# A change to a kernel

A Trainium2 kernel in raw Bass. Each change is traced through the code before it is run; then its result is given, and at the end why.

## The inputs

From the reference program:

~~~python
D_MODEL = 2048
BATCH = 1
SEQ = 256
DEPTH = 1
GRID_W = 64
CTX_LEN = 256
HEAD_DIM = 128
N_Q_HEADS = 16
N_KV_HEADS = 4
Q_PER_KV = N_Q_HEADS // N_KV_HEADS
ATTN_WIDTH = N_Q_HEADS * HEAD_DIM
KV_WIDTH = N_KV_HEADS * HEAD_DIM
N_FOURIER_GROUPS = 4
FOURIER_GROUP_DIM = 256
FOURIER_WIDTH = N_FOURIER_GROUPS * FOURIER_GROUP_DIM
N_BRANCHES = 2
Q_END = ATTN_WIDTH
K_END = Q_END + KV_WIDTH
V_END = K_END + KV_WIDTH
F_END = V_END + FOURIER_WIDTH
IN_WIDTH = F_END + N_BRANCHES * D_MODEL
D_FF = 4 * D_MODEL
N_MOD = 6
Q_BLOCK = 128
ROPE_THETA = 10000.0
ROPE_AXIS_PAIRS = HEAD_DIM // 4
EPS = 1e-6
kernel_name = 'hybrid_gqa_fnet_adaln_prefix_block'
_drawn_inputs = setup_inputs
def setup_inputs(seed: int = 0) -> dict:
    key = jax.random.key(seed)
    ks = jax.random.split(key, 17)
    def nrm(k, shape, scale):
        return jax.random.normal(k, shape, dtype=jnp.float32) * scale
    return {
        'x': nrm(ks[0], (BATCH, SEQ, D_MODEL), 1.0),
        'c': nrm(ks[1], (BATCH, D_MODEL), 1.0),
        'ctx': nrm(ks[2], (BATCH, CTX_LEN, D_MODEL), 1.0),
        'c_ctx': nrm(ks[3], (D_MODEL,), 1.0),
        'w_ada': nrm(ks[4], (DEPTH, D_MODEL, N_MOD * D_MODEL), 0.5 * D_MODEL ** -0.5),
        'b_ada': nrm(ks[5], (DEPTH, N_MOD * D_MODEL), 0.02),
        'norm1_g': 1.0 + nrm(ks[6], (DEPTH, D_MODEL), 0.02),
        'w_in': nrm(ks[7], (DEPTH, D_MODEL, IN_WIDTH), D_MODEL ** -0.5),
        'q_norm_g': 1.0 + nrm(ks[8], (DEPTH, HEAD_DIM), 0.02),
        'k_norm_g': 1.0 + nrm(ks[9], (DEPTH, HEAD_DIM), 0.02),
        'w_attn_o': nrm(ks[10], (DEPTH, ATTN_WIDTH, D_MODEL), ATTN_WIDTH ** -0.5),
        'w_fourier': nrm(ks[11], (DEPTH, FOURIER_WIDTH, D_MODEL), FOURIER_WIDTH ** -0.5),
        'w_out': nrm(ks[12], (DEPTH, D_MODEL, D_MODEL), D_MODEL ** -0.5),
        'norm2_g': 1.0 + nrm(ks[13], (DEPTH, D_MODEL), 0.02),
        'w1': nrm(ks[14], (DEPTH, D_MODEL, D_FF), D_MODEL ** -0.5),
        'w2': nrm(ks[15], (DEPTH, D_FF, D_MODEL), D_FF ** -0.5),
        'final_norm_g': 1.0 + nrm(ks[16], (D_MODEL,), 0.02),
    }
def setup_inputs(seed=0):
    import zlib
    import numpy as np
    out = dict(_drawn_inputs(seed))
    spreads = {}
    factors = {'ctx': 6.324,
     'norm1_g': 8.0,
     'q_norm_g': 8.0,
     'k_norm_g': 8.0,
     'norm2_g': 5.904,
     'final_norm_g': 2.914}
    for name, (base, spread) in spreads.items():
        noise = np.random.default_rng([zlib.crc32(name.encode()), seed]).standard_normal(out[name].shape)
        drawn = base * np.exp(spread * noise) if base else spread * noise
        out[name] = jnp.asarray(drawn.astype(out[name].dtype))
    for name, factor in factors.items():
        out[name] = (out[name] * factor).astype(out[name].dtype)
    return out
~~~

## The kernel

This version passes the check below. Parts that the changes do not touch are left out, as marked.

~~~python
from contextlib import ExitStack
import numpy as np
import concourse.bass as bass
from concourse import mybir
F32 = mybir.dt.float32
F32R = mybir.dt.float32r
ALU = mybir.AluOpType
ACT = mybir.ActivationFunctionType
AX = mybir.AxisListType
P = 128
D = 2048
T = 256
TB = T // P
KT = D // P
HD = 128
NH = 16
NKV = 4
QPK = NH // NKV
DFF = 4 * D
FW = 1024
FG = 256
NE = FG // 2 + 1
NO = FG // 2 - 1
NC = 1024
HC = 512
EPS = 1e-6
SCALE = HD ** -0.5
K0, V0, FO0, GA0, GF0 = 2048, 2560, 3072, 4096, 6144
RAW = 8
SPL = 4
AHEAD = 2
AHEAD_MODS = 2
GROUPS = 4
CHUNKS = [("K", 8), ("V", 8), ("F", 16), ("Q0", 16), ("Q1", 16), ("GA0", 16), ("GA1", 16),
          ("GF0", 16), ("GF1", 16), ("A0", 16), ("B0", 8), ("A1", 16), ("B1", 8), ("O0", 16), ("O1", 16)]
CI = {name: i for i, (name, _) in enumerate(CHUNKS)}
MODS = [kind + str(q) for q in range(4) for kind in "SC"]
TWO_BLOCKS = ["K", "V"] + MODS
MOD_BANK = {"S": 4, "C": 7}
K_AMONG = {("S1", 6), ("C1", 2), ("S2", 6), ("C2", 2), ("S3", 6)}
K_LEAD = 3
# ... lines 42 to 48 left out
MODS_END = len(TILES)
for _name, _n in CHUNKS:
    TILES += [(_name, k) for k in range(_k if _name == "K" else 0, _n)]
LAST = {name: m for m, (name, _) in enumerate(TILES)}
FIRST = {name: TILES.index((name, 0)) for name in LAST}
# ... lines 54 to 58 left out
SPLITS = [m for m, (name, _) in enumerate(TILES) if name not in MODS]
NTH = {m: n for n, m in enumerate(SPLITS)}
SLOT_OF = {m: n % SPL for m, n in NTH.items()}
BEFORE = {m: SPLITS[n - SPL] if n >= SPL else None for m, n in NTH.items()}
# ... lines 63 to 72 left out
ADA_COLS = [6, 7, 8, 9, 4, 5, 10, 11]
FETCH = [m for m, (name, _) in enumerate(TILES[:MODS_END]) if name in MODS]
# ... lines 75 to 80 left out
STREAM = []
ADA_AT = {}
ADA_END = {}
# ... lines 84 to 96 left out
STREAM_AT = {("M", m): i for i, (kind, m, _) in enumerate(STREAM) if kind == "M"}
K_TILES = dict(CHUNKS)["K"]
K_AT = [TILES.index(("K", k)) for k in range(K_TILES)]
MODULATE = {K_AT[k] - 2: k for k in range(5)} | {K_AT[k]: k for k in (5, 6, 7)}
X_IN = {n: n for n in range(4)}
SQX = {4 + 2 * n: n for n in range(4)}
XN = {11 + n: n for n in range(4)}
TAB_K = 44
MOD_COLS = {LAST[name] + (3 if name != MODS[-1] else 0): p for p, name in enumerate(MODS)}
MOD_ADD = {LAST[name] + 5: p for p, name in enumerate(MODS[:-1])}
XTR = {14 + 2 * n: (("x", "c")[n % 2], n // 2) for n in range(16)}
FOUR1 = {FIRST["Q0"] + 1 + d: d for d in range(8)}
FOUR2 = {FIRST["Q0"] + 9 + g: g for g in range(4)}
FOUR_LO = {FIRST["Q0"] + 10 + g: g for g in range(4)}
KTR = {FIRST["V"] + 6 + t: t for t in range(4)}
SQ_Q = {FIRST["Q0"] + 16 + g: (0, g) for g in range(4)} | {FIRST["Q1"] + 17 + 2 * g: (1, g) for g in range(4)}
ROPE_Q = {FIRST["Q0"] + 17 + g: (0, g) for g in range(4)} | {FIRST["Q1"] + 19 + 2 * g: (1, g) for g in range(4)}
QTR = {FIRST["Q0"] + 19 + g: (0, g) for g in range(4)} | {FIRST["Q1"] + 21 + 2 * g: (1, g) for g in range(4)}
UNITS = NH * TB
SLOT0 = FIRST["Q1"] + 8
SLOTS = {SLOT0 + 2 * u: u for u in range(UNITS + 3)}
OH = {SLOT0 + 2 * UNITS + 1 + g: g for g in range(4)}
OL = {SLOT0 + 2 * (UNITS + 2) + g: g for g in range(4)}
MTR = {FIRST["B0"] + 10 + g: (0, g) for g in range(4)} | {FIRST["O0"] + 1 + g: (1, g) for g in range(4)}
ROWS_FIRST = (0, 2, 1, 3)
LAST_BANKS = (0, 2, 4, 6, 1, 3, 5, 7)
POOL_ADDS = (1, 3, 5)
XS_NOW = 3
G1_LOAD, G2_LOAD = FIRST["Q0"] + 24, FIRST["A0"] + 4
X_LOAD = {FIRST["B1"] + 4 + 4 * i: i for i in range(4)}
ADA_SUM = {m + 1: (jc, 0) for m, jc in ADA_END.items() if jc < 6} | {m + 6: (jc, 1) for m, jc in ADA_END.items() if jc in (4, 5)}
GATE2 = [("ada", jc, half) for jc in (6, 7) for half in range(2)]
MISC = [("vec", 0)]
for _m in range(M1):
    if _m in MOD_COLS:
# ... lines 132 to 147 left out
MISC_AT, _uses = {}, {4: 0, 5: 0, 6: 0, 7: 0}
# ... lines 149 to 156 left out
    else:
        _b = (5, 6, 7)[_turn % 3]
        _turn += 1
    MISC_AT[_key] = (_b, _uses[_b])
    _uses[_b] += 1
HI = [("f", g) for g in range(4)] + [("o", g) for g in range(4)]
HI += [("m", k) for k in MTR.values()] + [("xs", k) for k in range(KT)]
HI_AT = {key: i + 1 for i, key in enumerate(HI)}
def block_program(nc, x, c, ctx_, c_ctx, w_ada, b_ada, norm1_g, w_in, q_norm_g, k_norm_g,
                  w_attn_o, w_fourier, w_out, norm2_g, w1, w2, final_norm_g,
                  identity, pairs, dft, rope_c, rope_s, out):
    with ExitStack() as stack:
        base = (nc.sbuf_base + 63) // 64 * 64
# ... lines 170 to 176 left out
        def place(name, shape, dt, region, skip=0):
            return nc.alloc_sbuf_tensor_at(name, shape, dt, offset=where[region] + skip)
        def little(name, shape, dt=F32):
            t = nc.alloc_sbuf_tensor_at(name, shape, dt, offset=small[0])
            n = 4
            for d in shape[1:]:
                n *= d
            small[0] += (n + 31) // 32 * 32
            return t
# ... lines 186 to 196 left out
        h2T = [place(f"h2T{i}", [P, KT, T], F32R, "h", i * 16384) for i in range(2)]
# ... lines 198 to 221 left out
        x1 = place("x1", [P, TB, D], F32, "kv")
        scr = place("scr", [P, 4, HC], F32, "f")
        junk_1 = place("junk_1", [P, 4, HC], F32, "f", 8192)
        xs = place("xs", [P, TB, D], F32, "x")
        hs = place("hs", [P, TB, NC], F32, "f")
        hmod2 = place("hmod2", [P, 2, 2, T], F32, "f", 8192)
# ... lines 228 to 244 left out
        mods2 = little("mods2", [P, 2, KT])
        gain2 = little("gain2", [P, KT])
# ... lines 247 to 252 left out
        ss1 = little("ss1", [P, TB, 4])
        ss2 = little("ss2", [P, TB, 4])
        msum = little("msum", [P, 16])
        msum2 = little("msum2", [P, 4])
        half_neg = little("half_neg", [P, 16])
# ... lines 258 to 262 left out
        rs1 = little("rs1", [P, TB])
        rs2 = little("rs2", [P, TB])
# ... lines 265 to 269 left out
        bank = [stack.enter_context(nc.psum_tensor(f"bank{i}", [P, HC], F32)) for i in range(8)]
        def hi_slot(m):
            return wh[:, SLOT_OF[m], :]
        def lo_slot(m):
            return wl[:, SLOT_OF[m], :]
        def wait_x2(eng, i):
            n = sum(j <= i for j in POOL_ADDS)
            if i in POOL_ADDS:
                eng.wait_ge(x2_pool, n)
            else:
                eng.wait_ge(x2_ready, i + 1 - n)
        def last_part(t_all, b):
            n, half, t = b // 4, b // 2 % 2, b % 2
            return t_all[:, t, n * NC + half * HC:n * NC + (half + 1) * HC]
        def sem(name):
            return stack.enter_context(nc.semaphore(name))
# ... lines 286 to 298 left out
        dve_step = sem("dve_step")
# ... lines 300 to 303 left out
        rstd_ready = sem("rstd_ready")
# ... lines 305 to 315 left out
        misc_free = {b: sem(f"misc_free{b}") for b in (5, 6, 7)}
# ... lines 317 to 324 left out
        hi_done = sem("hi_done")
# ... lines 326 to 332 left out
        o_ready = sem("o_ready")
        ol_done = sem("ol_done")
        mid_done = sem("mid_done")
        x1_ready = sem("x1_ready")
        sq1_ready = sem("sq1_ready")
        xs_ready = sem("xs_ready")
        hT_full = sem("hT_full")
        hid_ready = sem("hid_ready")
        hs_hi = sem("hs_hi")
        hs_lo = sem("hs_lo")
        z_full = sem("z_full")
        gz_ready = sem("gz_ready")
        x2_ready = sem("x2_ready")
        x2_pool = sem("x2_pool")
        sq2_ready = sem("sq2_ready")
        res_ready = sem("res_ready")
        block = stack.enter_context(nc.Block())
        def misc_wait_full(eng, key):
            b, n = MISC_AT[key]
            eng.wait_ge(misc_full[b], n + 1)
            return bank[b]
        def misc_wait_freed(eng, key):
            b, n = MISC_AT[key]
            eng.wait_ge(misc_free[b], n + 1)
        def wait_bank(eng, ci, last, b):
            if b < 3:
                eng.wait_ge(bank_full, 3 * ci + b + 1)
            else:
                eng.wait_ge(gemm_done, last + 1)
        @block.sync
        def _(sp):
            def slot_free(s):
                if s < RAW:
                    return
                kind, a, k = STREAM[s - RAW]
                if kind == "M" and TILES[a][0] in MODS:
                    sp.wait_ge(gemm_done, a + 1)
                elif kind == "M":
                    sp.wait_ge(wl_done, NTH[a] + 1)
                else:
                    sp.wait_ge(mac_step, a * KT + k + 1)
# ... lines 374 to 409 left out
            def load_w1(i, k):
                s = S1 + k
                if isinstance(i, int) and i == 0 and k < RAW:
                    slot_free(s)
                else:
                    sp.wait_ge(wl_done, i * KT + (W1 + k - RAW + 1))
                sp.dma_start(raw[:, s % RAW, :], w1[k * P:(k + 1) * P, bass.ts(i, NC)])\
                    .then_inc(raw_full[s % RAW], 16)
# ... lines 418 to 437 left out
        def _(pool):
            nc.gpsimd.memset(ones[:], 1.0).then_inc(const_set, 1)
            nc.gpsimd.memset(cc32[:], 0.0).then_inc(const_set, 1)
            nc.gpsimd.memset(half_neg[:], -0.5).then_inc(const_set, 1)
            pool.wait_ge(const_set, 3)
            steps = [0]
            def then(ins):
                steps[0] += 1
                ins.then_inc(pool_step, 1)
                pool.wait_ge(pool_step, steps[0])
            def rstd(result, total, mean, width, n):
                then(nc.gpsimd.tensor_scalar(mean, total, 1.0 / width, EPS, ALU.mult, ALU.add))
                return nc.gpsimd.tensor_tensor(result, mean, half_neg[:, 0:n], ALU.pow)
            pool.wait_ge(sqx_ready, 4)
            rstd(rsx[:], ssx[:], msum[:, 0:4], D, 4).then_inc(rstd_ready, 1)
            pool.wait_ge(sqk_ready, 16)
            pool.wait_ge(rstd_ready, 1)
            rstd(rsk[:], ssk[:], msum[:], HD, 16).then_inc(rstd_ready, 1)
            for ch in range(2):
                pool.wait_ge(sqq_ready, 16 * (ch + 1))
                pool.wait_ge(rstd_ready, 2 + ch)
                then(rstd(rsq[:, ch, :], ssq[:, ch, :], msum[:], HD, 16))
                then(nc.gpsimd.tensor_scalar(qs[:, ch, :], rsq[:, ch, :], SCALE, None, ALU.mult))
                nc.gpsimd.tensor_scalar(nqs[:, ch, :], qs[:, ch, :], -1.0, None, ALU.mult).then_inc(rstd_ready, 1)
            for parts, result, seen, before, n in ((ss1, rs1, sq1_ready, (6, 8), 4), (ss2, rs2, sq2_ready, (4, 8), 6)):
                for t in range(TB):
                    for i in (POOL_ADDS if parts is ss2 else ()):
                        if i // 4 == t:
                            pool.wait_ge(gz_ready, POOL_ADDS.index(i) + 1)
                            b = LAST_BANKS[i]
                            nc.gpsimd.tensor_tensor(last_part(x1, b), last_part(x1, b), scr2[:, b, :], ALU.add)\
                                .then_inc(x2_pool, 1)
                    pool.wait_ge(seen, before[t])
                    pool.wait_ge(rstd_ready, n + t)
                    then(nc.gpsimd.tensor_tensor(parts[:, t, 0:2], parts[:, t, 0:2], parts[:, t, 2:4], ALU.add))
                    then(nc.gpsimd.tensor_tensor(msum2[:, 0:1], parts[:, t, 0:1], parts[:, t, 1:2], ALU.add))
                    rstd(result[:, t:t + 1], msum2[:, 0:1], msum2[:, 1:2], D, 1).then_inc(rstd_ready, 1)
        @block.scalar
        def _(act):
            act.dma_start(ident[:], identity).then_inc(ident_in, 16)
            act.dma_start(pair_sum[:], pairs).then_inc(ident_in, 16)
            act.dma_start(rows[0:16, :], c.rearrange("(r n) -> r n", n=P)).then_inc(vec_in, 16)
            act.dma_start(rows[16:32, :], c_ctx.rearrange("(r n) -> r n", n=P)).then_inc(vec_in, 16)
# ... lines 481 to 483 left out
            act.dma_start(rows[96:128, :], b_ada[3 * D:5 * D].rearrange("(r n) -> r n", n=P)).then_inc(vec_in, 16)
            b0 = misc_wait_full(act, ("vec", 0))
            nc.scalar.activation(cols[:], b0[:, 0:P], ACT.Copy).then_inc(misc_free[MISC_AT["vec", 0][0]], 1)
            misc_wait_freed(act, ("vec", 0))
            nc.scalar.activation(th[:], cols[:, 0:2 * KT].rearrange("p (v k) -> p v k", v=2), ACT.Tanh, scale=0.5)\
                .then_inc(tanh_ready, 1)
            def split_hi(slot_wait, s, slot, n_raw):
                act.wait_ge(raw_full[s % RAW], n_raw)
                if slot_wait is not None:
                    act.wait_ge(gemm_done, slot_wait)
                nc.scalar.activation(slot, raw[:, s % RAW, :], ACT.Copy).then_inc(wh_done, 1)
            def modulate_hi(k):
                for vv, dst in enumerate((hT, cT)):
                    n = 2 * k + vv
                    act.wait_ge(h_tmp, 2 * n + 2)
                    nc.scalar.activation(dst[0][:, 2 * k:2 * k + 2, :], hmod[:, vv, :, :], ACT.Copy).then_inc(h_hi, 1)
            def evacuate(name, func, dest, **kw):
                for b in range(4):
                    wait_bank(act, CI[name], LAST[name], b)
                    nc.scalar.activation(dest(b), bank[b][:], func, **kw).then_inc(bank_free, 1)
            def cut(t, col):
                return lambda b: t[:, b % 2, col + b // 2 * HC:col + (b // 2 + 1) * HC]
            def squares(src, junk, total, seen, n):
                for h in range(4):
                    if n + h:
                        act.wait_ge(seen, n + h)
                    nc.scalar.activation(junk(h), src(h), ACT.Square, accum_out=total(h)).then_inc(seen, 1)
            def post(m):
                name, k = TILES[m]
# ... lines 513 to 625 left out
                for ch in range(2):
                    if m == LAST[f"GA{ch}"]:
                        if ch == 0:
                            misc_wait_full(act, ("q", (1, 3)))
                        evacuate(f"GA{ch}", ACT.Tanh, cut(gateA, ch * NC), scale=0.5)
                    if m == LAST[f"GF{ch}"]:
                        evacuate(f"GF{ch}", ACT.Tanh, cut(gateF, ch * NC), scale=0.5)
                if m in OH:
# ... lines 634 to 636 left out
                    nc.scalar.activation(oS[0][:, 4 * g:4 * g + 4, :], oT[:, 4 * g:4 * g + 4, :], ACT.Copy)\
                        .then_inc(hi_done, 1)
                if m in MTR:
                    ch, g = MTR[m]
                    b = misc_wait_full(act, ("m", (ch, g)))
                    f = 8 * ch + 2 * g
                    nc.scalar.activation(mT[0][:, f:f + 2, :].rearrange("p f t -> p (f t)"), b[:], ACT.Copy, scale=0.5)\
                        .then_inc(hi_done, 1)
                for ch in range(2):
                    if m == LAST[f"O{ch}"]:
                        for i, b in enumerate(ROWS_FIRST if ch else range(4)):
                            n = 4 * ch + i
                            act.wait_ge(x1_ready, n + 1)
                            if n:
                                act.wait_ge(sq1_ready, n)
                            nc.scalar.activation(junk_1[:, b, :], cut(x1, ch * NC)(b), ACT.Square,
                                                 accum_out=ss1[:, b % 2, 2 * ch + b // 2:2 * ch + b // 2 + 1])\
                                .then_inc(sq1_ready, 1)
                            for key in {1: GATE2[:1], 2: GATE2[1:2], 3: GATE2[2:]}.get(i, []) if ch else []:
                                _, jc, half = key
                                bank_g = misc_wait_full(act, key)
                                nc.scalar.activation(acc[:, jc % 2, half * HC:(half + 1) * HC], bank_g[:], ACT.Copy)\
                                    .then_inc(misc_free[MISC_AT[key][0]], 1)
            def modulate2_hi(g):
                b = misc_wait_full(act, ("xs", g))
                for j in range(2):
                    f = 2 * g + j
                    nc.scalar.activation(h2T[0][:, f, :], b[:, j * T:(j + 1) * T], ACT.Identity,
                                         bias=mods2[:, 0, f:f + 1], scale=gain2[:, f:f + 1]).then_inc(hi_done, 1)
            for m, (name, k) in enumerate(TILES):
                s = STREAM_AT["M", m]
                if name not in MODS:
                    split_hi(None if BEFORE[m] is None else BEFORE[m] + 1, s, hi_slot(m), 16 * (s // RAW + 1))
                for before in POSTS.get(m, []):
                    post(before)
                if m in MODULATE:
                    modulate_hi(MODULATE[m])
            def hi_1(i, k):
                s = S1 + k
                split_hi(i * KT + (M1 + k - SPL + 1), s, wh[:, k % SPL, :], i * (16 * KT // RAW) + 16 * (s // RAW + 1))
            def hidden(i, g):
                act.wait_ge(hT_full, i * 4 + (g + 1))
                nc.scalar.activation(hid[:, bass.ds(i * 8 + 2 * g, 2), :], bank[4 + g][:].rearrange("p (f t) -> p f t", f=2),
                                     ACT.Square).then_inc(hid_ready, 1)
# ... lines 681 to 694 left out
            def hi_2(g, j):
                s = S1 + j
                if j % 4 == 0:
                    q = j // 4
                    if not (isinstance(g, int) and g == 0):
                        act.wait_ge(gemm_done, g * 8 + (M2 + j - 4))
                    nc.scalar.activation(hidS[0][:, q, :, :], hid[:, bass.ds(g * 4 + 2 * q, 2), :], ACT.Copy)\
                        .then_inc(hs_hi, 1)
                split_hi(g * 8 + (M2 + j - SPL + 1), s, wh[:, j % SPL, :],
                         g * (16 * 8 // RAW) + 16 * ((s + (M2 - M1)) // RAW + 1))
            for j in range(8):
                hi_2(0, j)
                if j == 1:
                    for g in range(4):
                        hidden(N1 - 1, g)
            with nc.scalar.Fori(1, N2 // 8) as g:
                for j in range(8):
                    hi_2(g, j)
            for i, b in enumerate(LAST_BANKS):
                n, half, t = b // 4, b // 2 % 2, b % 2
                wait_x2(act, i)
                if i:
                    act.wait_ge(sq2_ready, i)
                nc.scalar.activation(junk_2[:, b, :], x1[:, t, n * NC + half * HC:n * NC + (half + 1) * HC], ACT.Square,
                                     accum_out=ss2[:, t, 2 * n + half:2 * n + half + 1]).then_inc(sq2_ready, 1)
        @block.vector
        def _(dve):
            steps = [0]
            def then(ins):
                steps[0] += 1
                ins.then_inc(dve_step, 1)
                dve.wait_ge(dve_step, steps[0])
            dve.wait_ge(tanh_ready, 1)
            then(nc.vector.tensor_scalar(th[:], th[:], 1.0, 0.5, ALU.add, ALU.mult))
            nc.vector.tensor_tensor(cc[:].rearrange("p k v -> p v k"), th[:],
                                    cols[:, 0:2 * KT].rearrange("p (v k) -> p v k", v=2), ALU.mult).then_inc(cc_ready, 1)
            dve.wait_ge(const_set, 3)
            dve.wait_ge(cc_ready, 1)
            nc.vector.tensor_copy(cc32[:, :, 0:2], cc[:]).then_inc(cc_ready, 1)
            def rope_tables(which):
                pair = gq[:, which, :].rearrange("p (j two) -> p j two", two=2)
                for t in range(TB):
                    then(nc.vector.tensor_tensor(tabC[:, t, :], ropeC[:, t, :], gq[:, which, :], ALU.mult))
                    s_in = ropeS[:, t, :].rearrange("p (j two) -> p j two", two=2)
                    s_out = tabS[:, t, :].rearrange("p (j two) -> p j two", two=2)
                    for e in range(2):
                        then(nc.vector.tensor_tensor(s_out[:, :, e], s_in[:, :, e], pair[:, :, 1 - e], ALU.mult))
            def mod_columns(p):
                quarter, kind = divmod(p, 2)
                b = misc_wait_full(dve, ("mod", p))
                f = slice(4 * quarter, 4 * quarter + 4)
                bias = cols[:, 64 + 16 * kind + 4 * quarter:68 + 16 * kind + 4 * quarter]
                mine = b[:, 0:8].rearrange("p (f v) -> p f v", v=2)
                for vv in range(2):
                    ins = nc.vector.tensor_tensor(mods[:, kind, f, vv], mine[:, :, vv], bias, ALU.add)
                    if vv == 0:
                        then(ins)
                ins.then_inc(misc_free[MISC_AT["mod", p][0]], 1)
                if kind == 1:
                    misc_wait_freed(dve, ("mod", p))
                    for vv in range(2):
                        g = cols[:, 32 + 4 * quarter:36 + 4 * quarter]
# ... lines 757 to 760 left out
            def modulate(k):
# ... lines 762 to 764 left out
                for vv, src in enumerate((xhT, chT)):
                    misc_wait_freed(dve, (("x", "c")[vv], k))
                    for j in range(2):
                        f = 2 * k + j
                        nc.vector.tensor_scalar(hmod[:, vv, j, :], src[:, f, :], gain1[:, f, vv:vv + 1],
                                                mods[:, 0, f, vv:vv + 1], ALU.mult, ALU.add).then_inc(h_tmp, 1)
                for vv, dst in enumerate((hT, cT)):
                    n = 2 * k + vv
# ... lines 773 to 776 left out
            def split_lo(n_wh, s, hi, lo):
                dve.wait_ge(wh_done, n_wh)
                nc.vector.tensor_tensor(lo, raw[:, s % RAW, :], hi.bitcast(F32), ALU.subtract)\
                    .then_inc(wl_done, 1)
# ... lines 781 to 796 left out
            def rotate(src, dst, t, n):
                c_b = tabC[:, t, :].unsqueeze(1).to_broadcast([P, n, HD])
                s_b = tabS[:, t, :].rearrange("p (j two) -> p j two", two=2)
                s4 = src.rearrange("p (h j two) -> p h j two", h=n, two=2)
                d4 = dst.rearrange("p (h j two) -> p h j two", h=n, two=2)
                for e in range(2):
                    then(nc.vector.tensor_tensor(d4[:, :, :, e], s4[:, :, :, 1 - e],
                                                 s_b[:, :, e].unsqueeze(1).to_broadcast([P, n, HD // 2]), ALU.mult))
                s3 = src.rearrange("p (h d) -> p h d", h=n)
                then(nc.vector.tensor_tensor(s3, s3, c_b, ALU.mult))
                return nc.vector.tensor_tensor(dst, dst, src, ALU.add)
            def cut(t, col):
                return lambda b: t[:, b % 2, col + b // 2 * HC:col + (b // 2 + 1) * HC]
            def post(m):
# ... lines 811 to 878 left out
                if m in SLOTS:
                    u = SLOTS[m]
                    if u < UNITS:
# ... lines 882 to 884 left out
                        then(nc.vector.tensor_reduce(mx[:, u:u + 1], bank[4][:], AX.X, ALU.max))
                        dve.wait_ge(rstd_ready, 3 + h // 8)
                        nc.vector.tensor_tensor(nb[:, u:u + 1], mx[:, u:u + 1], nqs[:, h // 8, col:col + 1], ALU.mult)\
                            .then_inc(nb_ready, 1)
# ... lines 889 to 894 left out
                if m in OL:
                    g = OL[m]
                    dve.wait_ge(pv_done, UNITS)
                    dve.wait_ge(hi_done, HI_AT["o", g])
                    nc.vector.tensor_tensor(oS[1][:, 4 * g:4 * g + 4, :], oT[:, 4 * g:4 * g + 4, :],
                                            oS[0][:, 4 * g:4 * g + 4, :].bitcast(F32), ALU.subtract).then_inc(ol_done, 1)
                for ch in range(2):
                    if m == LAST[f"A{ch}"]:
# ... lines 903 to 908 left out
                    if m == LAST[f"B{ch}"]:
# ... lines 910 to 914 left out
                        for b in range(4):
                            dve.wait_ge(bank_free, 4 * CI[f"B{ch}"] + b + 1)
                            part = cut(gateA, ch * NC)(b)
                            nc.vector.tensor_tensor(part, part, cut(gateF, ch * NC)(b), ALU.add).then_inc(mid_done, 1)
                    if m == LAST[f"O{ch}"]:
                        dve.wait_ge(xr_in, 16 * 4)
                        for i, b in enumerate(ROWS_FIRST if ch else range(4)):
# ... lines 922 to 928 left out
                            part = cut(x1, ch * NC)(b)
                            nc.vector.tensor_tensor(part, part, scr[:, i, :], ALU.add).then_inc(x1_ready, 1)
                if m in MTR:
                    ch, g = MTR[m]
                    b = misc_wait_full(dve, ("m", (ch, g)))
                    dve.wait_ge(hi_done, HI_AT["m", (ch, g)])
                    f = 8 * ch + 2 * g
                    nc.vector.scalar_tensor_tensor(mT[1][:, f:f + 2, :].rearrange("p f t -> p (f t)"), b[:], 0.5,
                                                   mT[0][:, f:f + 2, :].rearrange("p f t -> p (f t)").bitcast(F32),
                                                   ALU.mult, ALU.subtract)\
                        .then_inc(misc_free[MISC_AT["m", (ch, g)][0]], 1)
            def modulate2_lo(g):
                b = misc_wait_full(dve, ("xs", g))
                dve.wait_ge(hi_done, HI_AT["xs", 2 * g + 1])
                if g >= 2:
                    misc_wait_freed(dve, ("xs", g - 2))
                for j in range(2):
                    f = 2 * g + j
                    then(nc.vector.tensor_scalar(hmod2[:, g % 2, j, :], b[:, j * T:(j + 1) * T], gain2[:, f:f + 1],
                                                 mods2[:, 0, f:f + 1], ALU.mult, ALU.add))
                nc.vector.tensor_tensor(h2T[1][:, 2 * g:2 * g + 2, :], hmod2[:, g % 2, :, :],
                                        h2T[0][:, 2 * g:2 * g + 2, :].bitcast(F32), ALU.subtract)\
                    .then_inc(misc_free[MISC_AT["xs", g][0]], 1)
            for m, (name, k) in enumerate(TILES):
                if name not in MODS:
                    split_lo(NTH[m] + 1, STREAM_AT["M", m], hi_slot(m), lo_slot(m))
                if m in MOD_ADD:
                    mod_columns(MOD_ADD[m])
                if m in MODULATE:
# ... lines 958 to 964 left out
            def lo_1(i, k):
                split_lo(i * KT + (W1 + k + 1), S1 + k, wh[:, k % SPL, :], wl[:, k % SPL, :])
            def relu(i):
                for b in range(4):
                    if b < 3:
                        dve.wait_ge(bank_full, i * 3 + (3 * CI1 + b + 1))
                    else:
                        dve.wait_ge(gemm_done, i * KT + (M1 + KT))
                    if b == 0:
                        if not (isinstance(i, int) and i == 0):
                            dve.wait_ge(hT_full, i * 4)
                    nc.vector.tensor_scalar(hs[:, b % 2, b // 2 * HC:(b // 2 + 1) * HC], bank[b][:], 0.0, None, ALU.max)\
                        .then_inc(bank_free, 1)
            for k in range(KT):
                lo_1(0, k)
                if k < AHEAD:
                    post(M1 - AHEAD + k)
                if k == AHEAD - 1:
                    for t in range(TB):
                        dve.wait_ge(rstd_ready, 5 + t)
                        for half in range(2):
                            nc.vector.tensor_scalar(xs[:, t, half * NC:(half + 1) * NC], x1[:, t, half * NC:(half + 1) * NC],
                                                    rs1[:, t:t + 1], None, ALU.mult).then_inc(xs_ready, 1)
                    dve.wait_ge(g_done, 2)
                    for g in range(XS_NOW):
                        modulate2_lo(g)
                if AHEAD <= k and XS_NOW + k - AHEAD < 8:
                    modulate2_lo(XS_NOW + k - AHEAD)
                if k in (10, 12):
                    half = (k - 10) // 2
                    dve.wait_ge(g2_in, 16)
                    for key in GATE2[2 * half:2 * half + 2]:
                        misc_wait_freed(dve, key)
                    part = g2row[:, half * NC:(half + 1) * NC]
                    then(nc.vector.tensor_tensor(part, part, acc[:, half, :], ALU.add))
# ... lines 1000 to 1004 left out
            def lo_2(g, j):
                if j % 4 == 0:
                    q = j // 4
                    dve.wait_ge(hs_hi, g * 2 + (q + 1))
                    nc.vector.tensor_tensor(hidS[1][:, q, :, :], hid[:, bass.ds(g * 4 + 2 * q, 2), :],
                                            hidS[0][:, q, :, :].bitcast(F32), ALU.subtract).then_inc(hs_lo, 1)
                split_lo(g * 8 + (W2 + j + 1), S1 + j, wh[:, j % SPL, :], wl[:, j % SPL, :])
            for j in range(8):
# ... lines 1013 to 1018 left out
            for i, b in enumerate(LAST_BANKS):
# ... lines 1020 to 1025 left out
                then(ins)
                nc.vector.tensor_tensor(last_part(x1, b), last_part(x1, b), scr2[:, b, :], ALU.add).then_inc(x2_ready, 1)
            dve.wait_ge(fg_in, 16)
            wait_x2(dve, 7)
            for t in range(TB):
                dve.wait_ge(rstd_ready, 7 + t)
                wait_x2(dve, POOL_ADDS[-1])
                for half in range(2):
                    part = slice(half * NC, (half + 1) * NC)
                    nc.vector.scalar_tensor_tensor(res[:, t, part], x1[:, t, part], rs2[:, t:t + 1], fgrow[:, part],
                                                   ALU.mult, ALU.mult).then_inc(res_ready, 1)
        @block.tensor
        def _(pe):
            def misc_take(key):
                b, n = MISC_AT[key]
                if n:
                    pe.wait_ge(misc_free[b], n)
                return bank[b], misc_full[b]
            def products(b, terms, start, stop):
                for j, (a_hi, a_lo, w_hi, w_lo) in enumerate(terms):
                    first, last = start and j == 0, stop and j == len(terms) - 1
                    nc.tensor.matmul(bank[b][:], a_hi, w_hi, start=first, stop=False)
                    nc.tensor.matmul(bank[b][:], a_hi, w_lo, start=False, stop=False)
                    ins = nc.tensor.matmul(bank[b][:], a_lo, w_hi, start=False, stop=last)
                return ins
            def tile_products(a, k, slot, banks, start, stop, free=None):
                for n, b in enumerate(banks):
                    half, t = n // 2, n % 2
                    if free is not None:
                        pe.wait_ge(bank_free, free + n)
                    w = slice(half * HC, (half + 1) * HC)
                    cols_t = slice(t * P, (t + 1) * P)
                    ins = products(b, [(a[0][:, k, cols_t], a[1][:, k, cols_t], wh[:, slot, w], wl[:, slot, w])], start, stop)
                    if n == 3:
                        ins.then_inc(gemm_done, 1)
                    elif stop:
                        ins.then_inc(bank_full, 1)
# ... lines 1063 to 1068 left out
            def token_transposes(key, src, f0):
                b, full = misc_take(key)
                for n in range(4):
                    f, t = f0 + n // 2, n % 2
                    ins = nc.tensor.transpose(b[:, n * P:(n + 1) * P], src[:, t, f * P:(f + 1) * P], ident[:])
                ins.then_inc(full, 1)
# ... lines 1075 to 1180 left out
            for m, (name, k) in enumerate(TILES):
# ... lines 1182 to 1213 left out
                else:
# ... lines 1215 to 1217 left out
                    if name == "B0" and k == 0:
                        for g in range(4):
                            misc_wait_freed(pe, ("four2", g))
                    if name[0] == "O" and k % 2 == 0 and name == "O0":
                        misc_wait_freed(pe, ("m", divmod(k // 2, 4)))
                    if m == M1 - 2:
                        continue
# ... lines 1225 to 1230 left out
                                ins.then_inc(bank_full, 1)
                        ins.then_inc(gemm_done, 2)
                    else:
                        tile_products(a, k, m % SPL, range(4), k == 0, last, 4 * CI[name] - 3 if k == 0 else None)
                hook(m)
            def xs_transposes(g):
                pe.wait_ge(xs_ready, 3 if g < 4 else 4)
                token_transposes(("xs", g), xs, 2 * g)
            pe.wait_ge(mac_step, KT * 8)
            for key in GATE2:
                _, jc, half = key
                b, full = misc_take(key)
                nc.tensor.matmul(b[:], ones[:], acc[:, jc % 2, half * HC:(half + 1) * HC], start=True, stop=True)\
                    .then_inc(full, 1)
            for g in range(XS_NOW):
                xs_transposes(g)
            pe.wait_ge(bank_free, 4 * CI1)
            def first_product(i, k):
                pe.wait_ge(wl_done, i * KT + (W1 + k + 1))
                if isinstance(i, int) and i == 0 and k % 2 == 0:
                    misc_wait_freed(pe, ("xs", k // 2))
                tile_products(h2T, k, k % SPL, range(4), k == 0, k == KT - 1,
                              i * 4 + (4 * CI1 - 3) if k == 0 else None)
            def hidden_transposes(i, g):
                if g == 0:
                    pe.wait_ge(bank_free, i * 4 + 4 * (CI1 + 1))
                if isinstance(i, int) and i == 0:
                    if g in (1, 2, 3):
                        pe.wait_ge(misc_free[4 + g], _uses[4 + g])
                else:
                    pe.wait_ge(hid_ready, i * 4 + (g - 3))
                for n in range(4):
                    f, t = 2 * g + n // 2, n % 2
                    ins = nc.tensor.transpose(bank[4 + g][:, n * P:(n + 1) * P], hs[:, t, f * P:(f + 1) * P], ident[:])
                ins.then_inc(hT_full, 1)
# ... lines 1266 to 1280 left out
            def second_product(g, j, start):
                if j % 4 == 0:
                    pe.wait_ge(hs_lo, g * 2 + (j // 4 + 1))
                pe.wait_ge(wl_done, g * 8 + (W2 + j + 1))
                n = j % 2
                if start and j == 0:
                    pe.wait_ge(bank_free, 4 * (CI1 + N1))
                if start and j == 1:
                    pe.wait_ge(hid_ready, 4 * N1)
                q, e = divmod(j // 2, 2)
                tile_products([hidS[0][:, q, :, :], hidS[1][:, q, :, :]], e, j % SPL, range(4 * n, 4 * n + 4),
                              start and j < 2, False)
# ... lines 1293 to 1300 left out
            def last_products(b, blocks, stop):
                n, w, cols_t = b // 4, slice(b // 2 % 2 * HC, (b // 2 % 2 + 1) * HC), slice(b % 2 * P, (b % 2 + 1) * P)
                return products(b, [(hidS[0][:, 1, e, cols_t], hidS[1][:, 1, e, cols_t], wh[:, 2 * e + n, w],
                                     wl[:, 2 * e + n, w]) for e in blocks], False, stop)
# ... lines 1305 to 1312 left out
def constants():
# ... lines 1314 to 1323 left out
    return {
        "identity": np.eye(P, dtype=np.float32),
        "pairs": np.tile(np.eye(P // GROUPS, 2, dtype=np.float32), (GROUPS, 1)),
# ... lines 1327 to 1330 left out
INPUTS = ["x", "c", "ctx", "c_ctx", "w_ada", "b_ada", "norm1_g", "w_in", "q_norm_g", "k_norm_g", "w_attn_o",
          "w_fourier", "w_out", "norm2_g", "w1", "w2", "final_norm_g"]
def kernel(**inputs):
# ... lines 1334 to 1343 left out
    for name, a in arrays.items():
        args.append(nc.dram_tensor(name, a.shape, mybir.dt.from_np(a.dtype), kind="ExternalInput").ap())
    out = nc.dram_tensor("out_0", (T, D), F32, kind="ExternalOutput").ap()
# ... lines 1347 to 1350 left out
~~~

## The check

Each version is built for the chip and then run in the instruction-level simulator with its race detector on. The run must end, and the outputs must be finite and agree with the reference within bounds. A version can fail by a data race, a semaphore race, a deadlock, NaN or inf, wrong values, a read of memory that it has not written, or a refusal by the build. The simulator fills memory that was never written with NaN and refuses most reads of bytes that still belong to an earlier tile. The race detector takes semaphore waits and drains, with what follows from them, as order. Queue order serves between TensorE's matmuls and transposes, except in the row-tile case below; on another engine it does not order a compute instruction's write after an earlier compute instruction's read, whatever the distance. It also counts as data races, when nothing orders them, two engines on one PSUM bank and 32-partition quadrant, reads included; two matmuls from different row tiles of one tiling mode into one bank and quadrant; and two Pool instructions in which different Q7 cores both read or both write the same 16 partitions, the cores being counted from each operand's start partition. A wait on an engine's compute instruction covers its earlier compute instructions. Most reads of SBUF or PSUM bytes last written under another tensor's name are refused, padding included.

## Change 1, to the kernel above

~~~diff
--- before.py
+++ after.py
@@ -121,7 +121,9 @@
 ROWS_FIRST = (0, 2, 1, 3)
 LAST_BANKS = (0, 2, 4, 6, 1, 3, 5, 7)
 POOL_ADDS = (1, 3, 5)
+SQUARES2 = (0, 1, 2, 3, 4, 6, 5, 7)
 XS_NOW = 3
+XS_PARTS = [[(0, NC), (NC, D)], [(0, HC), (HC, NC), (NC, D)]]
 G1_LOAD, G2_LOAD = FIRST["Q0"] + 24, FIRST["A0"] + 4
 X_LOAD = {FIRST["B1"] + 4 + 4 * i: i for i in range(4)}
 ADA_SUM = {m + 1: (jc, 0) for m, jc in ADA_END.items() if jc < 6} | {m + 6: (jc, 1) for m, jc in ADA_END.items() if jc in (4, 5)}
@@ -336,6 +338,7 @@
         x1_ready = sem("x1_ready")
         sq1_ready = sem("sq1_ready")
         xs_ready = sem("xs_ready")
+        h2_first = sem("h2_first")
         hT_full = sem("hT_full")
         hid_ready = sem("hid_ready")
         hs_hi = sem("hs_hi")
@@ -459,7 +462,7 @@
                 then(rstd(rsq[:, ch, :], ssq[:, ch, :], msum[:], HD, 16))
                 then(nc.gpsimd.tensor_scalar(qs[:, ch, :], rsq[:, ch, :], SCALE, None, ALU.mult))
                 nc.gpsimd.tensor_scalar(nqs[:, ch, :], qs[:, ch, :], -1.0, None, ALU.mult).then_inc(rstd_ready, 1)
-            for parts, result, seen, before, n in ((ss1, rs1, sq1_ready, (6, 8), 4), (ss2, rs2, sq2_ready, (4, 8), 6)):
+            for parts, result, seen, early, n in ((ss1, rs1, sq1_ready, (5, 7), 4), (ss2, rs2, sq2_ready, (3, 7), 6)):
                 for t in range(TB):
                     for i in (POOL_ADDS if parts is ss2 else ()):
                         if i // 4 == t:
@@ -467,11 +470,16 @@
                             b = LAST_BANKS[i]
                             nc.gpsimd.tensor_tensor(last_part(x1, b), last_part(x1, b), scr2[:, b, :], ALU.add)\
                                 .then_inc(x2_pool, 1)
-                    pool.wait_ge(seen, before[t])
+                    pool.wait_ge(seen, early[t])
                     pool.wait_ge(rstd_ready, n + t)
-                    then(nc.gpsimd.tensor_tensor(parts[:, t, 0:2], parts[:, t, 0:2], parts[:, t, 2:4], ALU.add))
                     then(nc.gpsimd.tensor_tensor(msum2[:, 0:1], parts[:, t, 0:1], parts[:, t, 1:2], ALU.add))
-                    rstd(result[:, t:t + 1], msum2[:, 0:1], msum2[:, 1:2], D, 1).then_inc(rstd_ready, 1)
+                    then(nc.gpsimd.tensor_tensor(msum2[:, 0:1], msum2[:, 0:1], parts[:, t, 2:3], ALU.add))
+                    then(nc.gpsimd.tensor_scalar(msum2[:, 0:1], msum2[:, 0:1], 1.0 / D, EPS, ALU.mult, ALU.add))
+                    pool.wait_ge(seen, early[t] + 1)
+                    then(nc.gpsimd.tensor_scalar(msum2[:, 1:2], parts[:, t, 3:4], 1.0 / D, msum2[:, 0:1],
+                                                 ALU.mult, ALU.add))
+                    nc.gpsimd.tensor_tensor(result[:, t:t + 1], msum2[:, 1:2], half_neg[:, 0:1], ALU.pow)\
+                        .then_inc(rstd_ready, 1)
         @block.scalar
         def _(act):
             act.dma_start(ident[:], identity).then_inc(ident_in, 16)
@@ -710,11 +718,12 @@
             with nc.scalar.Fori(1, N2 // 8) as g:
                 for j in range(8):
                     hi_2(g, j)
-            for i, b in enumerate(LAST_BANKS):
+            for seen, i in enumerate(SQUARES2):
+                b = LAST_BANKS[i]
                 n, half, t = b // 4, b // 2 % 2, b % 2
                 wait_x2(act, i)
-                if i:
-                    act.wait_ge(sq2_ready, i)
+                if seen:
+                    act.wait_ge(sq2_ready, seen)
                 nc.scalar.activation(junk_2[:, b, :], x1[:, t, n * NC + half * HC:n * NC + (half + 1) * HC], ACT.Square,
                                      accum_out=ss2[:, t, 2 * n + half:2 * n + half + 1]).then_inc(sq2_ready, 1)
         @block.vector
@@ -937,6 +946,14 @@
                                                    mT[0][:, f:f + 2, :].rearrange("p f t -> p (f t)").bitcast(F32),
                                                    ALU.mult, ALU.subtract)\
                         .then_inc(misc_free[MISC_AT["m", (ch, g)][0]], 1)
+            def modulate2_first():
+                b = misc_wait_full(dve, ("xs", 0))
+                for j in range(2):
+                    then(nc.vector.tensor_scalar(hmod2[:, 0, j, :], b[:, j * T:(j + 1) * T], gain2[:, j:j + 1],
+                                                 mods2[:, 0, j:j + 1], ALU.mult, ALU.add))
+                    dve.wait_ge(hi_done, HI_AT["xs", j])
+                    nc.vector.tensor_tensor(h2T[1][:, j, :], hmod2[:, 0, j, :], h2T[0][:, j, :].bitcast(F32), ALU.subtract)\
+                        .then_inc((h2_first, misc_free[MISC_AT["xs", 0][0]])[j], 1)
             def modulate2_lo(g):
                 b = misc_wait_full(dve, ("xs", g))
                 dve.wait_ge(hi_done, HI_AT["xs", 2 * g + 1])
@@ -982,11 +999,12 @@
                 if k == AHEAD - 1:
                     for t in range(TB):
                         dve.wait_ge(rstd_ready, 5 + t)
-                        for half in range(2):
-                            nc.vector.tensor_scalar(xs[:, t, half * NC:(half + 1) * NC], x1[:, t, half * NC:(half + 1) * NC],
-                                                    rs1[:, t:t + 1], None, ALU.mult).then_inc(xs_ready, 1)
+                        for c0, c1 in XS_PARTS[t]:
+                            nc.vector.tensor_scalar(xs[:, t, c0:c1], x1[:, t, c0:c1], rs1[:, t:t + 1], None, ALU.mult)\
+                                .then_inc(xs_ready, 1)
                     dve.wait_ge(g_done, 2)
-                    for g in range(XS_NOW):
+                    modulate2_first()
+                    for g in range(1, XS_NOW):
                         modulate2_lo(g)
                 if AHEAD <= k and XS_NOW + k - AHEAD < 8:
                     modulate2_lo(XS_NOW + k - AHEAD)
@@ -1234,7 +1252,7 @@
                         tile_products(a, k, m % SPL, range(4), k == 0, last, 4 * CI[name] - 3 if k == 0 else None)
                 hook(m)
             def xs_transposes(g):
-                pe.wait_ge(xs_ready, 3 if g < 4 else 4)
+                pe.wait_ge(xs_ready, 3 if g < 2 else 4 if g < 4 else 5)
                 token_transposes(("xs", g), xs, 2 * g)
             pe.wait_ge(mac_step, KT * 8)
             for key in GATE2:
@@ -1247,8 +1265,11 @@
             pe.wait_ge(bank_free, 4 * CI1)
             def first_product(i, k):
                 pe.wait_ge(wl_done, i * KT + (W1 + k + 1))
-                if isinstance(i, int) and i == 0 and k % 2 == 0:
-                    misc_wait_freed(pe, ("xs", k // 2))
+                if isinstance(i, int) and i == 0:
+                    if k == 0:
+                        pe.wait_ge(h2_first, 1)
+                    elif k == 1 or k % 2 == 0:
+                        misc_wait_freed(pe, ("xs", k // 2))
                 tile_products(h2T, k, k % SPL, range(4), k == 0, k == KT - 1,
                               i * 4 + (4 * CI1 - 3) if k == 0 else None)
             def hidden_transposes(i, g):
~~~

### Trace

1. The diff in order:
- Constants: `SQUARES2` is a permutation of 0..7. `XS_PARTS` gives two column ranges for t=0 and three for t=1.
- New semaphore `h2_first`.
- Pool: `before` becomes `early`. The in-place pair sum on `parts` goes, replaced by a chain through `msum2[:, 0:1]` and `msum2[:, 1:2]`, with two waits on `seen` per t.
- ScalarE: the final squares run in `SQUARES2` order. Touches `ss2`, `sq2_ready`, `junk_2`.
- VectorE: new `modulate2_first()` on the PSUM bank of `("xs", 0)`, `hmod2[:, 0]`, `h2T[1]`, `hi_done`, `h2_first` and one `misc_free`.
- VectorE: `xs` written in five parts, `xs_ready` reaching 5. `modulate2_lo` starts at g=1.
- TensorE: thresholds on `xs_ready` become 3/4/5. `first_product` waits on `h2_first` for k=0 and on `misc_free` for k=1.

2. Squares order. Does `early` cover the right columns of `ss2`? `LAST_BANKS` gives i=0..3 → b=0,2,4,6 (t=0, columns 0,1,2,3). It gives i=4,6,5,7 → b=1,5,3,7 (t=1, columns 0,2,1,3). After 3 increments, t=0 has columns 0,1,2; the 4th adds column 3. After 7, t=1 has columns 0,2,1; the 8th adds column 3. This matches `early[t]` = 3, 7 and `early[t] + 1`. The ScalarE self-wait `act.wait_ge(sq2_ready, seen)` counts trips 1..7, so each square follows the last.

3. Can the new order block? `wait_x2(act, 6)`: n = 3, so `x2_ready` ≥ 4. The VectorE increments come at i=0,2,4,6,7, so i=6 is the fourth. `wait_x2(act, 5)` needs `x2_pool` ≥ 3. Pool's add for i=5 comes after its t=0 block, which needs `sq2_ready` 3 and 4, from squares 0..3. Those need only Pool adds 1 and 3, issued earlier. Squares 6 and 5 come before Pool's wait for 7. No cycle appears in the printed waits.

4. The same for `ss1`. For ch=0, order b=0,1,2,3 writes (t0,c0),(t1,c0),(t0,c1),(t1,c1). For ch=1, `ROWS_FIRST` 0,2,1,3 writes (t0,c2),(t0,c3),(t1,c2),(t1,c3). Count 5 gives t0 columns 0..2, 6 gives column 3; 7 and 8 do the same for t1. `early` (5, 7) is right.

5. Pool arithmetic. `msum2[:, 0:1]` = p0+p1, then +p2, then ×1/D + EPS; `msum2[:, 1:2]` = p3/D + that; then the power -0.5. That is the same mean plus EPS. Each intermediate goes through `then`, which waits on `pool_step`. The rewrite of `msum2` at the next t follows `pool.wait_ge(rstd_ready, n + t)`, which covers the previous power's read. The pointer scalar `msum2[:, 0:1]` is an fp32 [P,1] SBUF operand starting at partition 0, like the other operands, so the cores line up. Nothing printed objects to its form. `rstd_ready` still counts 5, 6, 7, 8.

6. `xs` parts. Does each transpose wait for its columns? `token_transposes(("xs", g), xs, 2 * g)` reads columns 256g to 256g+255 for both t. g=0,1: columns below 512, written by increment 1 (t=0, 0..1023) and 3 (t=1, 0..511). g=2,3: below 1024, increment 4. g=4..7: increment 5 covers all. The thresholds `3 if g < 2 else 4 if g < 4 else 5` agree.

7. `h2_first` and `first_product`. k=0 waits on `h2_first` ≥ 1, incremented by the subtract for j=0, which writes `h2T[1][:, 0, :]`. That subtract follows `hi_done` ≥ `HI_AT["xs", 0]`, so `h2T[0][:, 0, :]` is ready too. k=1 waits on the `misc_free` of `("xs", 0)`, incremented once, by the subtract for j=1. k=2 waits for `("xs", 1)`. The number of increments per bank is unchanged. `hmod2[:, 0]` is rewritten at g=2 after `misc_wait_freed(dve, ("xs", g - 2))`. These close.

8. `modulate2_first` and the bank itself. Who reads it? On VectorE: `b = misc_wait_full(dve, ("xs", 0))`, then `nc.vector.tensor_scalar(hmod2[:, 0, j, :], b[:, j * T:(j + 1) * T], ...)`, and only then `dve.wait_ge(hi_done, HI_AT["xs", j])`. On ScalarE, `modulate2_hi(0)`: `b = misc_wait_full(act, ("xs", 0))`, then two activations reading `b[:, j * T:(j + 1) * T]` for j=0 and j=1, with nothing between them. Both engines wait on the same increment by TensorE, and both read all 128 partitions of one bank.

9. Is any pair of those reads left unordered? In the old `modulate2_lo(0)`, `dve.wait_ge(hi_done, HI_AT["xs", 2 * g + 1])` stood before the first read of `b`, so both ScalarE reads were over. That wait has moved behind the reads. The call site of `modulate2_hi` lies in omitted lines, so for j=0 an unseen wait might order the engines one way.

10. The j=1 pair needs no unseen line. VectorE's read for j=1 comes after its wait for `HI_AT["xs", 0]`, so ScalarE's j=0 activation is complete. The wait for `HI_AT["xs", 1]` comes only after that read. ScalarE's j=1 activation follows its j=0 activation with no wait, so it cannot be held until VectorE's j=1 read is done: that read itself needs the j=0 activation's `hi_done`. Neither read waits for the other. Also, ScalarE's j=1 read uses columns 256..511 of the same 2 KiB bank, so the column split within the bank does not separate anything.

11. Does a read against a read count? The check counts two engines on one bank and quadrant, reads included. The Trainium skill's PSUM page says the same of the chip: ScalarE-read with VectorE-read on one bank and quadrant raises a collision whichever columns they touch, and the readers mostly get wrong data. So the pair in step 10 is a PSUM bank conflict. For g=1 and later, `modulate2_lo` keeps its `hi_done` wait ahead of its reads, so only group 0 is exposed.

12. Weighing. The reordered sums, the `xs` parts and the new counts all hold. The fault is the moved `hi_done` wait in `modulate2_first`: VectorE and ScalarE read the bank of `("xs", 0)` with no order between their j=1 reads, on every schedule. No deadlock or earlier fault appears in the printed lines. The forecast is a data race, reported as a PSUM bank conflict.

Verdict before the run: it fails with a data race (chance of passing: 4 in 100).

### Result

The version failed with a data race.

~~~text
PsumBankConflict: PSUM bank conflict (core 0): Activation READ(bank7) and the earlier DVE READ(bank7) both use PSUM bank 7, partitions 0-31, and nothing orders them: the earlier instruction is DVE instruction #683 and engine Activation is only synchronized with DVE instructions through #680.
Prior Instruction I-4509 : DVE TensorScalarPtr wait:S[misc_full7]>=12 out=[dt.float32@hmod2_97_set:[[1024, 128], [1, 256]]] in=[dt.float32@bank7_set:[[512, 128], [1, 256]], dt.float32@gain2_116_set:[[16, 128], [1, 1]], dt.float32@mods2_115_set:[[32, 128], [1, 1]]] op0=AluOpType.mult reverse0=False op1=AluOpType.add reverse1=False apply_transpose=False is_tensor_scalar_addr=False is_scalar_tensor_tensor=False is_tensor_tensor_scan=False negate_second_output=False  update:S[dve_step]++1
Current Instruction I-2586 : ACT Activation wait:S[misc_full7]>=12 out=[dt.float32r@h2T0_64_set:[[4096, 128], [1, 256]]] in=[dt.float32@bank7_set:[[512, 128], [1, 256]], dt.float32@mods2_115_set:[[32, 128], [1, 1]], dt.float32@gain2_116_set:[[16, 128], [1, 1]], 0] func=ActivationFunctionType.Identity  update:S[hi_done]++1
~~~

## Trying a fix

Steps 8 to 11 found this conflict. DVE #683 is likely the j=0 read: ACT's `misc_full7` wait carries `xs_ready` 3, #680, and #681 and #682 are later `xs` parts. Step 9 left that pair open. `HI_AT["xs", 1]` must precede both reads.

~~~diff
--- before.py
+++ after.py
@@ -949,8 +949,8 @@
             def modulate2_first():
                 b = misc_wait_full(dve, ("xs", 0))
+                dve.wait_ge(hi_done, HI_AT["xs", 1])
                 for j in range(2):
                     then(nc.vector.tensor_scalar(hmod2[:, 0, j, :], b[:, j * T:(j + 1) * T], gain2[:, j:j + 1],
                                                  mods2[:, 0, j:j + 1], ALU.mult, ALU.add))
-                    dve.wait_ge(hi_done, HI_AT["xs", j])
                     nc.vector.tensor_tensor(h2T[1][:, j, :], hmod2[:, 0, j, :], h2T[0][:, j, :].bitcast(F32), ALU.subtract)\
                         .then_inc((h2_first, misc_free[MISC_AT["xs", 0][0]])[j], 1)
~~~

Both ScalarE reads of the bank and both `h2T[0]` writes now precede the first VectorE read. `h2_first` still rises between the two subtracts, so the early handoff for k=0 stays. No count changes, and the ScalarE activations wait for nothing in `modulate2_first`, as in the passing version, so no cycle appears. The remaining risk is a fault this one hid, in the Pool chain or the reordered squares; both recount cleanly. Chance of passing: 90 in 100.

The patched version passed the check.

The run confirms that moving the `hi_done` wait clears the reported conflict, and shows no second fault; the patched version was not run on a chip. The patch cures the fault. "must precede both reads" in the try is too strong: a wait on ScalarE until VectorE had read would also order them. The patch gives up VectorE's j=0 read before ScalarE's j=1 activation ends.

## Why change 1 failed

The deciding rule is the check's, and for the chip the Trainium skill's PSUM page's: two engines on one bank and quadrant collide, ScalarE read with VectorE read included, whatever the columns. Before the change, `dve.wait_ge(hi_done, HI_AT["xs", 2 * g + 1])` kept them apart. That page measured error 1004 and mostly wrong data on trn2, so a run on a chip would risk both whenever the reads overlap.

The trace in hindsight. Steps 8 to 11 decided it and hold. Step 10 proves the j=1 pair from printed lines. The message prints no j, but the instruction numbers, set against the five `xs` parts, make j=0 likely, the pair that step 9 left open because the call of `modulate2_hi` is in left-out lines. The failing run stopped there, so it confirmed neither the reordered sums of steps 2 to 5 nor the `xs_ready` counts of step 6. The patched version keeps those lines unchanged and passed, which bears them out together, though no run tested any of them alone.

To carry over. When a wait on another engine's progress is moved later to start work earlier, list the PSUM reads and writes that it stood in front of: two engines that access one bank and quadrant need an order between them even if neither writes and their columns differ.
